# A change to a kernel

A Trainium2 kernel in raw Bass. Each change is traced through the code before it is run; then its result is given, and at the end why.

## The inputs

From the reference program:

~~~python
D_MODEL = 1024
BATCH = 1
SEQ = 512
DEPTH = 1
GLA_HEADS = 4
GLA_DK = 64
GLA_DV = 128
GLA_GATE_RANK = 16
GLA_GATE_TEMP = 16.0
GLA_CHUNK = 64
SWA_HEADS = 8
SWA_KV_HEADS = 2
SWA_HEAD_DIM = 64
SWA_WINDOW = 128
SWA_BLOCK = 128
PEER_HEADS = 8
PEER_N_KEYS = 128
PEER_N_EXPERTS = PEER_N_KEYS * PEER_N_KEYS
PEER_QUERY_DIM = 256
PEER_TOPK = 16
PEER_TOKEN_BLOCK = 128
RMS_EPS = 1e-6
GLA_QK_WIDTH = GLA_HEADS * GLA_DK
GLA_WIDTH = GLA_HEADS * GLA_DV
SWA_WIDTH = SWA_HEADS * SWA_HEAD_DIM
SWA_KV_WIDTH = SWA_KV_HEADS * SWA_HEAD_DIM
MIX_WIDTH = GLA_WIDTH + SWA_WIDTH
IN_WIDTH = 2 * GLA_QK_WIDTH + GLA_WIDTH + GLA_GATE_RANK + GLA_WIDTH + SWA_WIDTH + 2 * SWA_KV_WIDTH
CHUNK = 64
QBLK = 128
MIX_WIDTH_2 = D_MODEL
DIFF_QK_DIM = 64
DIFF_V_DIM = 2 * DIFF_QK_DIM
DIFF_HEADS = (MIX_WIDTH_2 // 2) // DIFF_V_DIM
SB_DIM = 64
SB_HEADS = (MIX_WIDTH_2 // 2) // SB_DIM
NUM_BUCKETS = 32
MAX_DISTANCE = 128
D_FF = ((8 * D_MODEL + 3 * 256 - 1) // (3 * 256)) * 256
EPS = 1e-6
def setup_inputs(seed=0):
    out = dict(first_inputs(seed))
    for name, value in second_inputs(seed + 1).items():
        if name != "x":
            out[name + "_2"] = value
    return out
def setup_inputs(seed=0):
    import zlib
    import numpy as np
    out = dict(_drawn_inputs(seed))
    spreads = {}
    factors = {'norm1_g': 5.772,
     'norm2_g': 8.0,
     'b_gla_alpha': 6.88,
     'gla_norm_g': 8.0,
     'swa_norm_g': 22.091,
     'q_norm_w_2': 2.971,
     'k_norm_w_2': 3.002,
     'lambda_q1_2': 7.538,
     'lambda_k1_2': 6.396,
     'lambda_q2_2': 194.56,
     'diff_out_norm_w_2': 2.878,
     'swa_sinks': 8.0,
     'lambda_k2_2': 64.0,
     'sb_out_norm_w_2': 3.68,
     'norm2_w_2': 2.775}
    for name, (base, spread) in spreads.items():
        noise = np.random.default_rng([zlib.crc32(name.encode()), seed]).standard_normal(out[name].shape)
        drawn = base * np.exp(spread * noise) if base else spread * noise
        out[name] = __import__('jax').numpy.asarray(drawn.astype(out[name].dtype))
    for name, factor in factors.items():
        out[name] = (out[name] * factor).astype(out[name].dtype)
    return out
~~~

## The kernel

This version passes the check below. Parts that the changes do not touch are left out, as marked.

~~~python
import numpy as np
import concourse.bass as bass
from concourse import mybir
from contextlib import ExitStack
from itertools import chain
F32 = mybir.dt.float32
F32R = mybir.dt.float32r
I32 = mybir.dt.int32
U32 = mybir.dt.uint32
ALU = mybir.AluOpType
ACT = mybir.ActivationFunctionType
AX_X = mybir.AxisListType.X
P = 128
S = 512
D = 1024
KD = D // P
TB = S // P
# ... lines 18 to 23 left out
PEER_H, N_KEYS, TOPK, QDIM = 8, 128, 16, 256
SLOTS = PEER_H * TOPK
# ... lines 26 to 43 left out
class Chain:
    def __init__(self, eng, sem):
        self.eng, self.sem, self.n, self.base = eng, sem, 0, 0
# ... lines 47 to 51 left out
    def link(self, ins):
        self.then(ins)
        self.sync()
class Kernel:
    def __init__(self, nc, ctx, ins, out):
        self.nc, self.ctx, self.i, self.out, self.tag = nc, ctx, ins, out, ""
        self.ps = [ctx.enter_context(nc.psum_tensor(f"ps{b}", [P, 512], F32)) for b in range(8)]
        self.pass_sem = ctx.enter_context(nc.semaphore("passed"))
        self.sems = []
    def sb(self, ctx, name, shape, dt=F32):
        return ctx.enter_context(self.nc.sbuf_tensor(name + self.tag, shape, dt))
    def sem(self, name):
        self.sems.append(self.nc.alloc_semaphore(name=name + self.tag))
# ... lines 65 to 72 left out
def mm(nc, out, lhsT, rhs, first=True, last=True):
# ... lines 74 to 78 left out
class Norm:
    def __init__(self, K, name, src, dst, dim, gains, ones, bank, rs, shifts=None, post=None):
        self.K, self.src, self.dst, self.dim, self.gains = K, src, dst, dim, gains
        self.ones, self.bank, self.rs, self.shifts, self.post = ones, bank, rs, shifts, post
        self.s_sq = K.sem(name + "_squared")
        self.s_sum = K.sem(name + "_summed")
        self.s_root = K.sem(name + "_root")
        self.s_inv = K.sem(name + "_inverse")
        self.s_out = K.sem(name + "_scaled")
        self.s_shift = K.sem(name + "_shifted") if shifts else None
# ... lines 89 to 116 left out
class Columns:
    def __init__(self, K, ctx, name, src, raw=3, split=3):
        self.K, self.src, self.RAW, self.SPLIT = K, src, raw, split
        self.raw = [K.sb(ctx, f"{name}_raw{r}", [P, D]) for r in range(raw)]
        self.hi = [K.sb(ctx, f"{name}_high{r}", [P, D], F32R) for r in range(split)]
        self.lo = [K.sb(ctx, f"{name}_low{r}", [P, D], F32R) for r in range(split)]
        self.s_land = [K.sem(f"{name}_landed{r}") for r in range(raw)]
        self.s_hi, self.s_lo, self.s_used = (K.sem(f"{name}_{n}") for n in ("high", "low", "used"))
# ... lines 125 to 138 left out
    def lows(self, pool, first=0, last=None):
# ... lines 140 to 143 left out
    def turned(self, pe, n, bank, x, cols=P, ready=None):
        hi, lo = (t[n % self.SPLIT][:, :].rearrange("p (k c) -> p k c", k=KD) for t in (self.hi, self.lo))
# ... lines 146 to 151 left out
    def rows(self, pe, n, banks, k0, x):
        nc = self.K.nc
        hi, lo = (t[n % self.SPLIT][:, :].rearrange("p (k c) -> p k c", k=2) for t in (self.hi, self.lo))
# ... lines 155 to 164 left out
def stage_front(K):
    nc, I = K.nc, K.i
    QK, A, RQ, KS, VS, VG = 0, 4, 5, 13, 15, 16
    with ExitStack() as ctx:
        w = Columns(K, ctx, "in1", [I["w_in_1"][n] for n in range(VG + KD // 2)])
        hi = K.sb(ctx, "h_high", [P, KD, S], F32R)
        lo = K.sb(ctx, "h_low", [P, KD, S], F32R)
# ... lines 172 to 191 left out
        s_pool, s_cst, s_dve = K.sem("pool_consts"), K.sem("dve_consts"), K.sem("front_dve")
# ... lines 193 to 212 left out
        def _(sp):
# ... lines 214 to 235 left out
            sp.dma_start(K.grow[:, :], I["b_ada"][0, 5 * D:6 * D].partition_broadcast(P)).then_inc(s_bg, 16)
# ... lines 237 to 239 left out
        def _(pool):
            n = 0
            def step(ins):
                nonlocal n
# ... lines 244 to 250 stand in the diff
            step(pool.affine_select(out=K.tri[:, :], in_=K.tri[:, :], compare_op=ALU.is_ge, fill=0.0,
                                    base=0, pattern=[[-1, P]], channel_multiplier=1))
            step(pool.affine_select(out=K.sbmask[:, :], in_=K.sbmask[:, :], compare_op=ALU.is_gt, fill=0.0,
# ... lines 254 to 277 left out
        def _(act):
# ... lines 279 to 295 left out
            act.dma_start(K.sinkb[:, :], I["swa_sinks"][0].partition_broadcast(P)).then_inc(s_small, 16)
# ... lines 297 to 299 left out
            for k in range(0, KD, 2):
                act.wait_ge(s_xt, k + 1)
                act.copy(K.xres[:, k, :], K.ps[k % 4][:, :]).then_inc(s_xe, 1)
# ... lines 303 to 330 left out
            w.high(act, VG + w.SPLIT)
            act.wait_ge(s_small, 32)
# ... lines 333 to 339 stand in the diff
                for b in range(TB):
                    last = nc.tensor.transpose(K.ps[k % 4][:, b * P:(b + 1) * P],
                                               xs[:, b, k * P:(k + 1) * P], K.ident[:, :])
# ... lines 343 to 346 left out
            nc.tensor.transpose(K.ps[4][:, 0:P], vecs, K.ident[:, :]).then_inc(s_vt, 1)
# ... lines 348 to 397 left out
        def _(dve):
# ... lines 399 to 406 left out
            def sums(first, last, mods, ring, landed, acc, done, step):
                for m in range(first, last):
# ... lines 409 to 413 left out
                    else:
                        dve.wait_ge(done, m - step + 1)
                        ins = dve.scalar_tensor_tensor(out=part, in0=wt, scalar=K.cact[:, k:k + 1], in1=part,
                                                       op0=ALU.mult, op1=ALU.add)
                    ins.then_inc(done, 1)
# ... lines 419 to 429 left out
            for k in range(KD):
# ... lines 431 to 433 left out
                dve.tensor_tensor(lo[:, k, :], K.hT[:, k, :], hi[:, k, :].bitcast(F32), ALU.subtract).then_inc(s_hl, 1)
            ch.link(dve.tensor_tensor(lamrhs[0:64, 0:1], K.vecT[0:64, V_LAMQ:V_LAMQ + 1],
                                      K.vecT[0:64, V_LAMK:V_LAMK + 1], ALU.mult))
            dve.tensor_tensor(lamrhs[64:128, 1:2], K.vecT[64:128, V_LAMQ:V_LAMQ + 1],
# ... lines 438 to 444 stand in the diff
            dve.tensor_tensor(si[:, :], si[:, :], ti[:, :], ALU.bitwise_xor).then_inc(s_cst, 1)
# ... lines 446 to 453 stand in the diff
            dve.wait_ge(s_z, 1)
            for t in range(2):
                dve.tensor_scalar(K.zT[:, t, :], K.ps[2 + 5 * t][:, :], K.vecT[:, V_BAL + t:V_BAL + t + 1], None,
                                  ALU.add).then_inc(s_ze, 1)
            rest(11, 17)
# ... lines 459 to 465 stand in the diff
            for g in range(SWA_KV):
# ... lines 467 to 475 left out
            dve.tensor_copy(K.vs[:, 1:TB + 1, :], K.ps[2][:, :].rearrange("p (a b) -> p a b", a=TB)).then_inc(s_vr, 1)
# ... lines 477 to 489 left out
class Gla:
    LEVEL, FIRST = 11.0, 6.0
    def __init__(self, K, ctx, end):
        self.K, self.end = K, end
# ... lines 494 to 511 left out
    def at(self, n):
        return self.FIRST + self.LEVEL * n
# ... lines 514 to 516 left out
        NL, K, ee, e1 = len(LEVELS), self.K, self.ee, self.e1
# ... lines 518 to 556 left out
        NL, K, bT, ee, qe, ke = len(LEVELS), self.K, self.bT, self.ee, self.qe, self.ke
        zv = K.zT[:, :, :].rearrange("p a b -> p (a b)")
        q, k = K.qkT[:, 0:2, :], K.qkT[:, 2:4, :]
        ch = Chain(dve, self.s_dve)
# ... lines 561 to 576 left out
        ch.link(dve.scalar_tensor_tensor(out=zv, in0=zv, scalar=0.0, in1=ee[0][:, :], op0=ALU.min, op1=ALU.subtract))
# ... lines 578 to 644 left out
        NL, K, qe, ke = len(LEVELS), self.K, self.qe, self.ke
# ... lines 646 to 695 left out
class Swa:
    STEPS = [(b, t) for t in range(SWA_H // 2) for b in range(TB)]
    STEP = 7.5
    def __init__(self, K, ctx, end):
        self.K, self.end = K, end
        self.sc = [K.sb(ctx, f"swa_s{i}", [P, 2, 256]) for i in range(2)]
        self.pr = [K.sb(ctx, f"swa_p{i}", [P, 2, 256]) for i in range(2)]
        self.pT = [K.sb(ctx, f"swa_pT{i}", [P, 512]) for i in range(2)]
        self.nm = [K.sb(ctx, f"swa_negmax{i}", [P, 2]) for i in range(2)]
        self.sm = [K.sb(ctx, f"swa_sum{i}", [P, 2]) for i in range(2)]
        self.es = [K.sb(ctx, f"swa_sink{i}", [P, 2]) for i in range(2)]
        self.oT = K.sb(ctx, "swa_o", [P, 4, S])
        rs = K.sb(ctx, "swa_rs", [P, S])
        self.s_dve, self.s_neg, self.s_r = K.sem("swa_dve"), K.sem("swa_sinks_negated"), K.sem("swa_inverse")
        self.s_s, self.s_b, self.s_m, self.s_e, self.s_n, self.s_t, self.s_te, self.s_o, self.s_oe = (
            K.sem("swa_" + n) for n in ("scores", "biased", "negmax", "exps", "probs", "turned", "turned_copied", "out", "out_copied"))
        self.norm = Norm(K, "swan", [self.oT[:, k, :] for k in range(4)], [K.mixT[:, 4 + k, :] for k in range(4)], 512,
                         [K.vecT[:, V_SWAG + k:V_SWAG + k + 1] for k in range(4)], K.ones[:, :], K.ps[4][:, :], rs[:, :])
    def at(self, i):
        return 4.0 + self.STEP * i
    def pe(self, pe):
        K, nc, n = self.K, self.K.nc, len(self.STEPS)
# ... lines 718 to 763 left out
    def dve(self, dve):
        K, n = self.K, len(self.STEPS)
        ch = Chain(dve, self.s_dve)
        sc, nm, sm, es, pr = self.sc, self.nm, self.sm, self.es, self.pr
        def first(i):
            b, t = self.STEPS[i]
            h0 = 4 * (t // 2) + t % 2
            heads = slice(h0, h0 + 3, 2)
# ... lines 772 to 799 left out
        K, n = self.K, len(self.STEPS)
# ... lines 801 to 868 left out
        first = min(live, key=lambda e: (e[0], e[1]))
# ... lines 870 to 877 left out
class Plan:
    def __init__(self):
        self.us = 0.0
    def take(self, lengths):
        at = []
        for n in lengths:
            at.append(self.us)
            self.us += n
        return at + [self.us]
class Gather:
    G, DIAGS, HG = 2, 4, 4
    FIRST = ((0, 2), (2, 2), (4, 4))
    LATER = ((0, 4), (4, 4))
    def __init__(self, K, ctx, blocks, rows, start, us, banks, ring, share=0, own=0):
        self.K, self.blocks, self.start, self.us, self.banks = K, blocks, start, us, banks
        self.n = len(blocks) * SLOTS
        HG, RING = self.HG, ring
# ... lines 895 to 902 left out
        self.cand = K.sb(ctx, "route_cand", [P, HG, TOPK, TOPK])
# ... lines 904 to 919 left out
        self.s_dve, self.s_d, self.s_e, self.s_idx, self.s_gate = (
            K.sem(n) for n in ("route_dve", "route_diff", "route_exp", "indices_ready", "gates_ready"))
        self.s_land = [K.sem(f"rows_landed{r}") for r in range(RING)]
# ... lines 923 to 926 left out
        self.groups = [(r, h0, nh) for r in range(len(blocks)) for h0, nh in (self.LATER if r else self.FIRST)]
    def at(self, n):
        return self.start + self.us * n
# ... lines 930 to 943 left out
        K = self.K
# ... lines 945 to 956 left out
        K = self.K
# ... lines 958 to 962 left out
        K = self.K
# ... lines 964 to 974 left out
    def route(self, dve, ch, i):
        K, (r, h0, HG) = self.K, self.groups[i]
        tb, w = self.blocks[r], HG * TOPK
        halves = [(h, c) for h in range(HG) for c in range(2)]
        m, mi, cand, ci = self.m[:, 0:HG], self.mi[:, 0:HG], self.cand[:, 0:HG], self.ci[:, 0:HG]
# ... lines 980 to 1042 left out
        ch.link(dve.scalar_tensor_tensor(out=idxf, in0=e12[:, 0, :], scalar=float(N_KEYS),
                                         in1=e12[:, 1, :], op0=ALU.mult, op1=ALU.add))
# ... lines 1045 to 1050 left out
    def dve(self, dve):
        K, G = self.K, self.G
        ch = Chain(dve, self.s_dve)
# ... lines 1054 to 1061 left out
        def add(n):
            b, s = divmod(n, SLOTS)
            v, x = self.ring[:, n % self.RING, D:2 * D], self.w[:, s:s + 1]
            dve.wait_ge(self.s_w, n + 1)
            if s < self.share:
                if n > self.share:
                    dve.wait_ge(self.s_y, 4 * b)
                ins = dve.tensor_scalar(self.acc[:, :], v, x, None, ALU.mult)
            else:
                dve.wait_ge(self.s_own, (n - self.alone) // self.share)
                ins = dve.scalar_tensor_tensor(out=self.acc[:, :], in0=v, scalar=x, in1=self.acc[:, :],
                                               op0=ALU.mult, op1=ALU.add)
            ins.then_inc(self.s_own, 1)
# ... lines 1075 to 1101 left out
        for place, _, b, s in queue:
            n = b * SLOTS + s
            yield place
            if s == 0:
                routing, done = nxt < len(self.groups), 0
# ... lines 1107 to 1139 left out
        K, G = self.K, self.G
# ... lines 1141 to 1194 left out
class BiasRows:
    def __init__(self, K, ctx, at, after):
        self.K, self.at, self.after = K, at, after
        self.row = K.sb(ctx, "bias_row", [P, DIFF_H, 640])
        self.s_row, self.s_rd = K.sem("bias_rows"), K.sem("bias_rows_stored")
        self.runs = bucket_runs()
    def dve(self, dve):
        for n, (b, lo, hi) in enumerate(self.runs):
            yield self.at + 3.0 * n
            for sem, value in self.after if n == 0 else ():
                dve.wait_ge(sem, value)
            dve.tensor_copy(self.row[:, :, lo:hi], self.K.relb[:, b * DIFF_H:(b + 1) * DIFF_H].unsqueeze(2)
                            .to_broadcast([P, DIFF_H, hi - lo])).then_inc(self.s_row, 1)
# ... lines 1208 to 1213 left out
class Weights:
    KK = 2
# ... lines 1216 to 1253 stand in the diff
        hi, lo = self.hi[n % self.SPLIT], self.lo[n % self.SPLIT]
        pe.wait_ge(self.s_lo, n + 1)
        for kk in range(self.KK):
# ... lines 1257 to 1262 left out
class Turn:
    def __init__(self, K, name, src, dst, banks, gains, at):
        self.K, self.src, (self.hi, self.lo), self.banks, self.gains, self.at = K, src, dst, banks, gains, at
        self.nb = len(src)
        self.s_t, self.s_h, self.s_l = K.sem(name + "_turned"), K.sem(name + "_high"), K.sem(name + "_low")
# ... lines 1268 to 1270 left out
    def pe(self, pe, ready):
        yield self.at
        for sem, value in ready:
            pe.wait_ge(sem, value)
# ... lines 1275 to 1279 left out
    def act(self, act):
        yield self.at
        for k in range(KD):
            act.wait_ge(self.s_t, k + 1 + (k + 1) % 2)
            act.activation(self.hi[:, k, :], self.bank(k), ACT.Copy, scale=self.gains[k]).then_inc(self.s_h, 1)
# ... lines 1285 to 1293 left out
class Norm2:
    def __init__(self, K, name, x, un, at, fin=None, lag=0.0):
        self.K, self.x, self.un, self.at, self.fin, self.nb, self.lag = K, x, un, at, fin, len(x), lag
        self.ss = K.sb(K.phase, name + "_sums", [P, 2, self.nb])
        self.s_act, self.s_dve = K.sem(name + "_on_act"), K.sem(name + "_on_dve")
        self.roots = self.nb + 1
        self.added = (self.s_dve, 1 + self.nb)
        self.done = (self.s_act, self.roots * (1 if fin is None else 2) + self.nb)
    def act(self, act, ready):
# ... lines 1303 to 1305 left out
        for b in range(nb):
            for sem, value in ready(b):
                act.wait_ge(sem, value)
            act.activation(self.un[:, b, :], self.x[b], ACT.Square, accum_out=self.ss[:, 0, b:b + 1]).then_inc(self.s_act, 1)
        act.wait_ge(self.s_act, nb)
        act.activation(self.ss[:, 0, :], self.ss[:, 0, :], ACT.Sqrt, **root).then_inc(self.s_act, 1)
        if self.fin is not None:
            yield self.at + 2 * self.lag
            for b in range(nb):
                act.wait_ge(self.s_dve, 1 + b + 1)
                act.activation(self.un[:, b, :], self.x[b], ACT.Square, accum_out=self.ss[:, 1, b:b + 1]).then_inc(self.s_act, 1)
# ... lines 1317 to 1320 left out
        act.wait_ge(self.s_dve, 1 if self.fin is None else nb + 2)
        for b in range(nb):
            act.activation(self.un[:, b, :], self.x[b], ACT.Copy, scale=self.ss[:, r, b:b + 1]).then_inc(self.s_act, 1)
    def dve(self, dve, ready=()):
# ... lines 1325 to 1330 left out
        for sem, value in ready:
            dve.wait_ge(sem, value)
        for b in range(self.nb):
            dve.scalar_tensor_tensor(out=self.x[b], in0=self.x[b], scalar=self.ss[:, 0, b:b + 1], in1=self.fin,
                                     op0=ALU.mult, op1=ALU.mult).then_inc(self.s_dve, 1)
        yield self.at + 3 * self.lag
# ... lines 1337 to 1345 stand in the diff
        self.ch = None
    def squares(self, act, i, bank):
        if i >= 2:
            act.wait_ge(self.s_sum, i - 1)
        act.activation(self.sq[i % 2][:, :], bank, ACT.Square).then_inc(self.s_sq, 1)
    def root(self, act, i):
        act.wait_ge(self.s_sum, i + 1)
        ss = self.ss[i % 2][:, :]
        act.activation(ss, ss, ACT.Sqrt, scale=1.0 / self.group, bias=self.K.eps[:, 0:1]).then_inc(self.s_root, 1)
# ... lines 1355 to 1360 left out
    def scale(self, dve, i, bank, out):
# ... lines 1362 to 1366 left out
        dve.tensor_tensor(out.rearrange("p (a b) -> p a b", b=self.group), bank.rearrange("p (a b) -> p a b", b=self.group),
                          ss[:, :].unsqueeze(2).to_broadcast([P, self.n, self.group]), ALU.mult).then_inc(self.s_out, 1)
class In2:
    ORDER = ("dq", "dk", "sq", "sk", "dv", "sv")
    TILE = {"dq": 0, "dk": 1, "dv": 2, "sq": 3, "sk": 4, "sv": 5}
    def __init__(self, K, W, plan, half, h, nat, one=False):
        self.K, self.W, self.h, self.half, self.nat, self.one = K, W, h, half, nat, one
# ... lines 1374 to 1380 stand in the diff
            K.sem("in2_" + n) for n in ("rows_copied", "values_copied", "turned", "turned_copied"))
    def bank(self, n, b):
# ... lines 1383 to 1385 left out
    def pe(self, pe):
        for n in range(6):
            for c in range(self.CH):
                yield self.at[n * self.CH + c]
                if n == 0 and c == 0:
                    pe.wait_ge(self.h.s_l, KD)
                if c == 0 and n in (2, 3):
                    pe.wait_ge(self.gn.s_out, (n - 1) * self.nb)
# ... lines 1394 to 1401 left out
    def turn(self, pe, n):
        for b in range(self.nb):
            if n < 2:
                pe.wait_ge(self.gn.s_out, n * self.nb + b + 1)
# ... lines 1406 to 1413 left out
    def act(self, act):
        for n in range(6):
# ... lines 1416 to 1426 left out
            if n < 4:
                yield self.at[(n + 1) * self.CH + self.CH - 2] + 0.1
                for b in range(self.nb):
                    act.wait_ge(self.s_t, n * self.nb + b + 1)
                    dst = (self.half.dqT, self.half.dkT, self.half.sqT, self.half.skT)[n](b)
                    src = self.K.ps[4 + b][:, :].rearrange("p (a b) -> p a b", b=P)
# ... lines 1433 to 1452 left out
    def done(self):
        return [(self.s_te, 4 * self.nb), (self.s_val, 2 * self.nb)]
class Diff:
    def __init__(self, K, plan, half, ready, bias, banks, turn_ready=(), values_ready=()):
        self.K, self.half, self.ready, self.bias, self.banks = K, half, ready, bias, banks
        self.turn_ready, self.values_ready = turn_ready, values_ready
        nb = self.nb = half.nb
        w = (half.b0 + nb) * P
        self.E = E = 2 if w <= 256 else 1
        self.per = DIFF_H // E
        self.steps = [(b, E * j) for b in range(nb) for j in range(self.per)]
        self.us = half.diff_us
        self.at = plan.take([half.diff_us] * len(self.steps) + [half.tail_us])
        self.sc = [K.sb(K.phase, f"d_s{i}", [P, 2, E, w]) for i in range(2)]
        self.pT = [K.sb(K.phase, f"d_pT{i}", [P, E, w]) for i in range(2)]
        self.nm = [K.sb(K.phase, f"d_negmax{i}", [P, 2, E]) for i in range(2)]
        self.sm = [K.sb(K.phase, f"d_sum{i}", [P, 2, E]) for i in range(2)]
        self.gn = GroupNorm(K, "d_norm", 128)
        self.deep = len(banks["s"]) // 2
        self.s_dve, self.s_s, self.s_b, self.s_m, self.s_e, self.s_n, self.s_t, self.s_te, self.s_o = (
            K.sem("d_" + n) for n in ("dve", "scores", "biased", "negmax", "exps", "attn", "turned", "turned_copied", "out"))
# ... lines 1474 to 1519 left out
        for sem, value in self.ready:
# ... lines 1521 to 1533 left out
        ch = Chain(dve, self.s_dve)
# ... lines 1535 to 1580 left out
    def act(self, act):
# ... lines 1582 to 1592 left out
        def copies(i):
# ... lines 1594 to 1597 left out
            act.copy(self.pT[i % 2][:, :, 0:w], self.turned(i)).then_inc(self.s_te, 1)
# ... lines 1599 to 1616 left out
    def done(self):
        return [(self.gn.s_out, self.nb)]
class Stick:
    PAIRS = ((0, 2), (1, 3), (4, 6), (5, 7))
    def __init__(self, K, plan, half, ready, banks):
        self.K, self.half, self.ready, self.banks = K, half, ready, banks
        self.nb, self.b0, self.b1 = half.nb, half.b0, half.b0 + half.nb
        self.steps = [(j, kb) for j in range(4) for kb in reversed(range(self.b1))]
        self.n = len(self.steps)
        self.us, self.deep = half.stick_us, half.deep
        self.at = plan.take([half.stick_us] * (self.n + 3) + [half.tail_us])
        q = 2 * self.nb * P
        self.z = [K.sb(K.phase, f"sb_z{i}", [P, q]) for i in range(4)]
        self.t1 = [K.sb(K.phase, f"sb_ln{i}", [P, q]) for i in range(2)]
# ... lines 1631 to 1637 stand in the diff
                                       "weights", "out"))
    def off(self, kb):
# ... lines 1640 to 1646 left out
    def pe(self, pe):
# ... lines 1648 to 1680 left out
        for sem, value in self.ready:
            pe.wait_ge(sem, value)
        done = 0
# ... lines 1684 to 1693 left out
    def act(self, act):
        NK = self.b1
        def copy(i):
            j, kb = self.steps[i]
            act.wait_ge(self.s_z, i + 1)
            if i >= 4:
                act.wait_ge(self.s_t2, i - 3)
            w = 2 * self.width(kb)
            act.activation(self.z[i % 4][:, 0:w], self.K.ps[self.banks["z"][i % 2]][:, 0:w], ACT.Copy,
                           scale=HD ** -0.5).then_inc(self.s_zc, 1)
# ... lines 1704 to 1735 left out
        ch = Chain(dve, self.s_dve)
# ... lines 1737 to 1788 left out
    def done(self):
        return [(self.gn.s_out, self.nb)]
class Out2:
    def __init__(self, K, W, plan, half, mix, banks):
# ... lines 1793 to 1799 stand in the diff
            for c in range(self.CH):
                yield self.at[n * self.CH + c]
                if n == 0 and c == 0:
                    pe.wait_ge(self.mix.s_l, KD)
# ... lines 1804 to 1813 left out
class Ffn:
    G = D_FF // 256
    def __init__(self, K, W, plan, half, h, up, acc):
        self.K, self.W, self.half, self.h, self.up, self.acc, self.nb = K, W, half, h, up, acc, half.nb
        self.CH = KD // W.KK
        lengths, tiles, self.order = [], [], []
        for g in range(self.G + 1):
# ... lines 1821 to 1835 stand in the diff
        w = self.nb * P
        self.silu = [K.sb(K.phase, f"ffn_silu{b}", [P, 256]) for b in range(self.nb)]
        self.prod = [K.sb(K.phase, f"ffn_prod{b}", [P, 256]) for b in range(self.nb)]
        self.hi = [K.sb(K.phase, f"ffn_high{i}", [P, 2, w], F32R) for i in range(2)]
        self.lo = [K.sb(K.phase, f"ffn_low{i}", [P, 2, w], F32R) for i in range(2)]
        self.s_silu, self.s_prod, self.s_t, self.s_hi, self.s_lo, self.s_x = (
            K.sem("ffn_" + n) for n in ("silu", "product", "turned", "high", "low", "added"))
        self.s_gated, self.s_out = K.sem("ffn_gated"), K.sem("rows_stored")
# ... lines 1844 to 1847 left out
    def tiles(self):
# ... lines 1849 to 1854 left out
        return max(n for (kind, i, c), _, n in self.tiles() if kind == "up" and i == g) + 1
    def pe(self, pe):
        for (kind, g, c), place, n in self.tiles():
            yield place
            if kind == "up":
                if n == self.first:
                    pe.wait_ge(self.h.s_l, KD)
                if c == 0 and self.free(g) > 0:
                    pe.wait_ge(self.s_lo, self.free(g))
# ... lines 1864 to 1897 left out
    def dve(self, dve):
        for (kind, g, c), place, n in self.tiles():
# ... lines 1900 to 1910 left out
            elif kind == "turn":
                yield place + 0.1 + 0.8 * self.lag
                for b in range(self.nb):
                    dve.wait_ge(self.s_hi, g * self.nb + b + 1)
                    hi = self.hi[g % 2][:, :, b * P:(b + 1) * P]
                    dve.tensor_tensor(self.lo[g % 2][:, :, b * P:(b + 1) * P],
                                      self.bank(g, b)[:, 0:256].rearrange("p (a b) -> p a b", b=P), hi.bitcast(F32),
                                      ALU.subtract).then_inc(self.s_lo, 1)
        yield self.at[-1]
        for c in range(2):
            dve.wait_ge(self.W.s_used, self.down_done(self.G - 1) - 1 + c)
            for b in range(self.nb):
                x = self.half.x[b][:, c * 512:(c + 1) * 512]
                dve.tensor_tensor(x, x, self.K.ps[self.acc[c * self.nb + b]][:, :], ALU.add).then_inc(self.s_x, 1)
# ... lines 1925 to 1933 left out
class Tail:
    G, CH = 4, 4
    def __init__(self, K, W, plan, b0, x, split, keep, us, gap, before=None, prompt=0):
        self.K, self.W, self.b0, self.x, self.nb, self.prompt = K, W, b0, x, 2, prompt
# ... lines 1938 to 1944 stand in the diff
            self.at_p += plan.take([us] * self.CH)[:self.CH]
# ... lines 1946 to 1952 stand in the diff
        self.at_s = [self.rowed(j) + 2.2 if j < prompt else self.at_p[self.CH * (j + 2)] for j in range(self.G - 1)]
        self.scored = [a + 0.6 for a in self.at_s] + [self.end]
        self.mix = K.mixT[:, :, b0 * P:(b0 + 2) * P]
# ... lines 1956 to 1979 left out
    def mod_rows(self, eng, after):
        for sem, value in after:
            eng.wait_ge(sem, value)
        for dst, r in ((self.gate1, 0), (self.shift2, 1), (self.g2, 2)):
            eng.dma_start(dst, self.K.mod_dram[r].partition_broadcast(P)).then_inc(self.s_rows, 16)
    def sp(self, sp, after=()):
        K = self.K
# ... lines 1987 to 2001 left out
        nc, W = self.K.nc, self.W
# ... lines 2003 to 2049 left out
    def places(self):
        at, n = self.at_p, self.G * self.CH
# ... lines 2052 to 2128 left out
    def add(self, dve, n, b):
        x = self.x[b][:, 512 * n:512 * n + 512]
        dve.wait_ge(self.s_gated, 4 * self.i + 2 * n + b + 1)
        dve.tensor_tensor(x, x, self.bank(n, b), ALU.add).then_inc(self.s_x, 1)
    def done(self):
        return [(self.s_sc[0], self.G), (self.s_sc[1], self.G)] + [
            (self.s_st[b], 16 * self.G) for b in range(2) if not self.direct(b)]
class Half:
    def __init__(self, K, ctx, b0, nb, before, diff_us, stick_us, tile_us, tail_us, lag=0.0, deep=2):
        self.K, self.b0, self.nb, self.before = K, b0, nb, before
        self.diff_us, self.stick_us, self.tile_us, self.tail_us = diff_us, stick_us, tile_us, tail_us
        self.lag, self.deep = lag, deep
        w = nb * P
        self.dkx = K.sb(ctx, "dkT", [P, DIFF_H, w])
        self.skx = K.sb(ctx, "skT", [P, SB_H // 2, w])
        self.dvx = K.sb(ctx, "dv_rows", [P, nb, 512])
        self.svx = K.sb(ctx, "sv_rows", [P, nb, 512])
    def place(self, ctx, x, queries):
        K, nb = self.K, self.nb
        self.loads, self.x = False, x
        mixed = K.mixT[:, :, :].rearrange("p k c -> p (k c)")
        self.mix = mixed[:, 0:nb * D].rearrange("p (b d) -> p b d", b=nb)
# ... lines 2151 to 2155 left out
        K, nb = self.K, self.nb
# ... lines 2157 to 2159 left out
    def sp(self, sp, at=-30.0, after=()):
        K = self.K
        yield at
        for sem, value in after:
# ... lines 2164 to 2168 left out
    def dve(self, dve, at=60.0):
# ... lines 2170 to 2182 left out
    def sq(self, j):
# ... lines 2184 to 2199 left out
def stage_first(K, half, x):
    nc, nb = K.nc, half.nb
# ... lines 2202 to 2215 stand in the diff
            tail_a = Tail(K, W, plan, 0, x[0:2], split, keep, 2.8, 14.0, None, 2)
            plan.us = g.at(13)
            tail_b = Tail(K, W, plan, 2, x[2:4], split, keep, 9.0, 14.0, tail_a)
            tail_a.sw = g.sw
            g.tails = [tail_a, tail_b]
        plan.us = begin
        with ExitStack() as c2:
# ... lines 2223 to 2225 left out
            with ExitStack() as K.phase:
# ... lines 2227 to 2229 left out
                t1 = Turn(K, "in2_rows", [un[:, b, :] for b in range(nb)], split, four,
# ... lines 2231 to 2236 left out
            with ExitStack() as K.phase:
                stick = Stick(K, plan, half, diff.done(), {"z": (0, 1), "r": (2, 3), "o": (4, 5)})
        K.phase = c1
        split = [K.sb(c1, f"turned_{n}", [P, KD, nb * P], F32R) for n in ("high", "low")]
        at = plan.take([half.tail_us])
        t2 = Turn(K, "mix", [half.mix[:, b, :] for b in range(nb)], split, four,
                  [K.diffw[:, 0:1]] * 4 + [K.vecT[:, V_SBN:V_SBN + 1]] * 4, at[0])
        o2 = Out2(K, W, plan, half, t2, (4, 5, 0, 1))
        at = plan.take([half.tail_us, half.tail_us])
        n2 = Norm2(K, "norm_ffn", half.x, un, at[0])
# ... lines 2247 to 2264 stand in the diff
                sp.dma_start(kraw[:, c, :], K.i[f"peer_keys_{c + 1}"][0]).then_inc(s_keys, 16)
        def rows_in(pool):
# ... lines 2267 to 2270 left out
            for n in range(2):
                pool.dma_start(K.mod_dram[2 * n:2 + n].rearrange("r (k p) -> (r k) p", p=P),
                               kraw[0:16 - 8 * n, n, :]).then_inc(s_mod, 16)
# ... lines 2274 to 2284 left out
        def copy_keys(act):
# ... lines 2286 to 2288 left out
            for n in range(2):
                act.copy(kraw[0:16 - 8 * n, n, :], K.ps[5][0:16 - 8 * n, n * P:(n + 1) * P]).then_inc(s_kc, 1)
        def constants(sp):
            yield begin - 60.0
            for sem, value in tail_b.done():
                sp.wait_ge(sem, value)
            sp.wait_ge(bias.s_rd, 16)
            sp.dma_start(fin, K.i["final_g"].partition_broadcast(P)).then_inc(s_fin, 16)
# ... lines 2297 to 2322 left out
def stage_half(K, half, x):
    nc, nb = K.nc, half.nb
# ... lines 2325 to 2331 stand in the diff
        with ExitStack() as K.phase:
            split = [K.sb(K.phase, f"in2_turned_{n}", [P, KD, nb * P], F32R) for n in ("high", "low")]
            t1 = Turn(K, "in2_rows", [un[:, b, :] for b in range(nb)], split, four,
# ... lines 2335 to 2339 left out
        with ExitStack() as K.phase:
            stick = Stick(K, plan, half, diff.done() + p2.done(), {"z": (0, 1), "r": (2, 3), "o": (4, 5)})
        K.phase = ctx
        split = [K.sb(ctx, f"turned_{n}", [P, KD, nb * P], F32R) for n in ("high", "low")]
        at = plan.take([half.tail_us])
        t2 = Turn(K, "mix", [half.mix[:, b, :] for b in range(nb)], split, four,
                  [K.diffw[:, 0:1]] * 4 + [K.vecT[:, V_SBN:V_SBN + 1]] * 4, at[0])
        o2 = Out2(K, W, plan, half, t2, (4, 5, 0, 1))
        at = plan.take([half.tail_us, half.tail_us])
# ... lines 2349 to 2351 left out
        ffn = Ffn(K, W, plan, half, t3, (4, 5, 6, 7), (0, 1, 2, 3))
# ... lines 2353 to 2377 left out
    K.idx = [K.sb(ctx, f"expert_idx{i}", [P, SLOTS], U32) for i in range(2)]
    K.gate = [K.sb(ctx, f"expert_gate{i}", [P, SLOTS]) for i in range(2)]
    x = [K.sb(ctx, f"x_rows{i}", [P, D])[:, :] for i in range(TB)]
    first = Half(K, ctx, 0, 2, None, 16.0, 11.0, 4.2, 8.0, 4.2, 1)
    K.tag = "_a"
    stage_first(K, first, x)
    K.recycle()
    K.tag = "_b"
    stage_half(K, Half(K, ctx, 2, 2, first, 4.0, 3.0, 2.8, 6.0), x[2:4])
def build(nc, I, out):
    with ExitStack() as ctx:
        K = Kernel(nc, ctx, I, out)
        K.x_rows = nc.dram_tensor("x_rows_dram", (TB, P, D), F32, kind="Internal").ap()
        K.mod_dram = nc.dram_tensor("mod_rows_dram", (3, D), F32, kind="Internal").ap()
        K.s_dram = nc.dram_tensor("s_dram", (TB, P, 2 * PEER_H, P), F32, kind="Internal").ap()
        K.uv = I["peer_uv"]
# ... lines 2394 to 2400 stand in the diff
        K.iota = K.sb(ctx, "iota", [P, P])
        K.vecT = K.sb(ctx, "vecT", [P, P])
        K.modT = K.sb(ctx, "modT", [P, 48])
        K.g1 = K.sb(ctx, "g1", [P, KD])
        K.g2 = K.sb(ctx, "g2", [P, KD])
        K.lam = K.sb(ctx, "lam", [P, 1])
# ... lines 2407 to 2434 left out
_INS = ["x", "c_columns", "w_ada", "b_ada", "norm1_g", "norm2_g", "w_in_1", "w_gla_alpha", "b_gla_alpha", "gla_norm_g",
        "swa_sinks", "swa_norm_g", "w_out_1", "w_peer_q", "peer_keys_1", "peer_keys_2", "peer_uv", "final_g",
        "norm1_w_2", "w_in_2", "q_norm_w_2", "k_norm_w_2", "lambda_q1_2", "lambda_k1_2", "lambda_q2_2",
        "lambda_k2_2", "diff_out_norm_w_2", "sb_out_norm_w_2", "w_out_2", "norm2_w_2", "w_gu",
        "w_down_2", "rel_bias_2"]
# ... lines 2440 to 2445 stand in the diff
    import numpy as _np
    import concourse.bacc as _bacc
    from concourse import mybir as _mybir
    from concourse.bass_utils import run_bass_kernel_spmd as _run
    nc = _bacc.Bacc("TRN2", target_bir_lowering=False, num_devices=1)
# ... lines 2451 to 2457 stand in the diff
    rank = _np.concatenate([w[:, COL_A:COL_A + RANK], _np.zeros((D, P - RANK), w.dtype)], axis=1)
    inputs["w_in_1"] = _np.concatenate(
        [_columns(_np, _np.concatenate([w[:, COL_QK:COL_QK + 512], rank, w[:, COL_RQ:COL_RQ + 1024], *keys,
                                        w[:, COL_VS:COL_VS + P]], axis=1)),
         _tiles(_np, w[:, COL_VG:COL_VG + 512]).reshape(-1, P, D)])
# ... lines 2463 to 2472 stand in the diff
        ins[name] = nc.dram_tensor(f"in_{name}_dram", a.shape, _mybir.dt.from_np(a.dtype), kind="ExternalInput").ap()
    out = nc.dram_tensor("out_0_dram", (1, S, D), F32, kind="ExternalOutput").ap()
# ... lines 2475 to 2477 left out
~~~

## The check

Each version is built for the chip and then run in the instruction-level simulator with its race detector on. The run must end, and the outputs must be finite and agree with the reference within bounds. A version can fail by a data race, a semaphore race, a deadlock, NaN or inf, wrong values, a read of memory that it has not written, or a refusal by the build. The simulator fills memory that was never written with NaN and refuses most reads of bytes that still belong to an earlier tile.

## Change 1, to the kernel above

~~~diff
--- before.py
+++ after.py
@@ -244,7 +244,7 @@
                 n += 1
                 ins.then_inc(s_pool, 1)
                 pool.wait_ge(s_pool, n)
-            for t in (K.ident, K.ones2, K.tri, K.sbmask, K.sbneg):
+            for t in (K.ident, K.tri, K.sbmask, K.sbneg):
                 step(pool.memset(t[:, :], 1.0 if t is K.tri or t is K.sbmask else 0.0))
             step(pool.affine_select(out=K.ident[:, :], in_=K.ident[:, :], compare_op=ALU.not_equal, fill=1.0,
                                     base=0, pattern=[[-1, P]], channel_multiplier=1))
@@ -333,7 +333,7 @@
         @block.tensor
         def _(pe):
             pe.wait_ge(s_x, 16)
-            pe.wait_ge(s_pool, 6)
+            pe.wait_ge(s_pool, 5)
             for k in range(KD):
                 if k >= 4:
                     pe.wait_ge([s_xe, s_xd][k % 2], (k - 4) // 2 + 1)
@@ -438,7 +438,7 @@
                               K.vecT[64:128, V_LAMK:V_LAMK + 1], ALU.mult).then_inc(s_lp, 1)
             dve.wait_ge(nm.s_sum, 1)
             rest(0, 8)
-            dve.wait_ge(s_pool, 13)
+            dve.wait_ge(s_pool, 12)
             for h in range(SWA_H):
                 ch.then(dve.tensor_scalar(K.swab[:, h, :], dist, -(2.0 ** -(h + 1)), None, ALU.mult))
             ch.sync()
@@ -446,8 +446,6 @@
             dve.wait_ge(s_le, 1)
             ch.link(dve.tensor_tensor(K.lam[:, :], lame[:, 0:1], lame[:, 1:2], ALU.subtract))
             ch.link(dve.tensor_scalar(K.lam[:, :], K.lam[:, :], LAMBDA_INIT, None, ALU.add))
-            ch.link(dve.memset(K.ones2[0:64, 0:64], 1.0))
-            ch.link(dve.memset(K.ones2[64:128, 64:128], 1.0))
             dve.wait_ge(w.s_used, A + 1)
             dve.tensor_copy(K.alrT[:, :], K.ps[A % 2][0:RANK, :]).then_inc(s_ed, 1)
             rest(8, 11)
@@ -459,7 +457,7 @@
             ch.link(dve.memset(K.scanmask[:, :], 1.0))
             ch.link(dve.memset(K.scanmask[:, 0:S:P], 0.0))
             ch.link(dve.tensor_scalar(K.diffw[:, :], K.vecT[:, V_DOUT:V_DOUT + 1], 1.0 - LAMBDA_INIT, None, ALU.mult))
-            dve.wait_ge(s_pool, 16)
+            dve.wait_ge(s_pool, 15)
             for n, t in enumerate([2 * hs for hs in LEVELS] + [1]):
                 ch.link(dve.tensor_scalar(K.lmask[:, n, :], si[:, :], float(t), None, ALU.is_lt))
             rest(17, 28)
@@ -1216,38 +1214,41 @@
     def __init__(self, K, ctx, raw, split, us):
         self.K, self.us, self.src, self.at = K, us, [], []
         self.RAW, self.SPLIT, self.LEAD = raw, split, split - 1
-        self.raw = [K.sb(ctx, f"w_raw{r}", [P, self.KK, 512]) for r in range(self.RAW)]
+        self.raw = [K.sb(ctx, f"w_raw{r}", [P, 2 * self.KK, 512]) for r in range(self.RAW)]
         self.hi = [K.sb(ctx, f"w_high{r}", [P, self.KK, 512], F32R) for r in range(self.SPLIT)]
         self.lo = [K.sb(ctx, f"w_low{r}", [P, self.KK, 512], F32R) for r in range(self.SPLIT)]
         self.s_land = [K.sem(f"weights_landed{r}") for r in range(self.RAW)]
         self.s_hi, self.s_lo, self.s_used = K.sem("weights_high"), K.sem("weights_low"), K.sem("weights_used")
-    def add(self, tiles, places):
-        first = len(self.src)
-        self.src += tiles
+    def add(self, pairs, places):
+        first = len(self.at)
+        assert len(places) == 2 * len(pairs)
+        self.src += pairs
         self.at += places
         return first
     def loads(self, sp):
-        for n, src in enumerate(self.src):
-            yield self.at[n] - 20.0
-            if n >= self.RAW:
-                sp.wait_ge(self.s_lo, n - self.RAW + 1)
-            sp.dma_start(self.raw[n % self.RAW][:, :, :], src).then_inc(self.s_land[n % self.RAW], 16)
+        for m, src in enumerate(self.src):
+            yield self.at[2 * m] - 20.0
+            if m >= self.RAW:
+                sp.wait_ge(self.s_lo, 2 * (m - self.RAW + 1))
+            sp.dma_start(self.raw[m % self.RAW][:, :, :], src).then_inc(self.s_land[m % self.RAW], 16)
+    def tile(self, n):
+        return self.raw[n // 2 % self.RAW][:, self.KK * (n % 2):self.KK * (n % 2 + 1), :]
     def place(self, n):
         return max(self.at[n - self.LEAD], self.at[n] - 15.0) if n >= self.LEAD else self.at[0] - 5.0
     def highs(self, act):
-        for n in range(len(self.src)):
+        for n in range(len(self.at)):
             yield self.place(n)
-            act.wait_ge(self.s_land[n % self.RAW], 16 * (n // self.RAW + 1))
+            act.wait_ge(self.s_land[n // 2 % self.RAW], 16 * (n // 2 // self.RAW + 1))
             if n >= self.SPLIT:
                 act.wait_ge(self.s_used, n - self.SPLIT + 1)
-            act.copy(self.hi[n % self.SPLIT][:, :, :], self.raw[n % self.RAW][:, :, :]).then_inc(self.s_hi, 1)
+            act.copy(self.hi[n % self.SPLIT][:, :, :], self.tile(n)).then_inc(self.s_hi, 1)
     def lows(self, eng, first=0, last=None):
-        for n in range(first, len(self.src) if last is None else last):
+        for n in range(first, len(self.at) if last is None else last):
             yield self.place(n)
             if n == first and n:
                 eng.wait_ge(self.s_lo, n)
             eng.wait_ge(self.s_hi, n + 1)
-            eng.tensor_tensor(self.lo[n % self.SPLIT][:, :, :], self.raw[n % self.RAW][:, :, :],
+            eng.tensor_tensor(self.lo[n % self.SPLIT][:, :, :], self.tile(n),
                                self.hi[n % self.SPLIT][:, :, :].bitcast(F32), ALU.subtract).then_inc(self.s_lo, 1)
     def product(self, pe, n, rows, banks, k0, first, last):
         nc = self.K.nc
@@ -1337,9 +1338,9 @@
         dve.wait_ge(self.s_act, 2 * self.roots)
         dve.reciprocal(self.ss[:, 1, :], self.ss[:, 1, :]).then_inc(self.s_dve, 1)
 class GroupNorm:
-    def __init__(self, K, name, group):
+    def __init__(self, K, name, group, room=None):
         self.K, self.n, self.group = K, 512 // group, group
-        self.sq = [K.sb(K.phase, f"{name}_sq{i}", [P, 512]) for i in range(2)]
+        self.sq = room or [K.sb(K.phase, f"{name}_sq{i}", [P, 512]) for i in range(2)]
         self.ss = [K.sb(K.phase, f"{name}_ss{i}", [P, 512 // group]) for i in range(2)]
         self.s_sq, self.s_sum, self.s_root, self.s_out, self.s_dve = (
             K.sem(f"{name}_{n}") for n in ("squares", "sums", "roots", "normed", "dve"))
@@ -1374,7 +1375,7 @@
         self.nb = half.nb
         self.CH = KD // W.KK
         self.at = plan.take([W.us] * (6 * self.CH) + [half.tail_us])
-        self.first = W.add([K.i["w_in_2"][self.TILE[t], c] for t in self.ORDER for c in range(self.CH)],
+        self.first = W.add([K.i["w_in_2"][self.TILE[t], c] for t in self.ORDER for c in range(self.CH // 2)],
                            self.at[:6 * self.CH])
         self.gn = GroupNorm(K, "qk", 64)
         self.s_copy, self.s_val, self.s_t, self.s_te = (
@@ -1631,7 +1632,7 @@
         self.t2 = [K.sb(K.phase, f"sb_x{i}", [P, q]) for i in range(2)]
         self.soft = [K.sb(K.phase, f"sb_sp{i}", [P, self.b1, q]) for i in range(self.deep)]
         self.a = [K.sb(K.phase, f"sb_a{i}", [P, self.b1, q]) for i in range(self.deep)]
-        self.gn = GroupNorm(K, "sb_norm", 64)
+        self.gn = GroupNorm(K, "sb_norm", 64, self.t1)
         self.s_dve, self.s_act = K.sem("sb_dve"), K.sem("sb_act")
         self.s_z, self.s_zc, self.s_nz, self.s_ln, self.s_sp, self.s_r, self.s_t2, self.s_a, self.s_pv = (
             K.sem("sb_" + n) for n in ("scores", "scores_copied", "negabs", "log", "softplus", "sums", "exponents",
@@ -1793,7 +1794,7 @@
         self.K, self.W, self.half, self.mix, self.banks, self.nb = K, W, half, mix, banks, half.nb
         self.CH = KD // W.KK
         self.at = plan.take([W.us] * (2 * self.CH))
-        self.first = W.add([K.i["w_out_2"][n, c] for n in range(2) for c in range(self.CH)], self.at[:2 * self.CH])
+        self.first = W.add([K.i["w_out_2"][n, c] for n in range(2) for c in range(self.CH // 2)], self.at[:2 * self.CH])
         self.s_x = K.sem("out2_added")
     def pe(self, pe):
         for n in range(2):
@@ -1821,15 +1822,14 @@
             if g < self.G:
                 for c in range(self.CH):
                     self.order.append(("up", g, c))
-                    tiles.append(K.i["w_gu"][g, c])
+                tiles += [K.i["w_gu"][g, c] for c in range(self.CH // 2)]
             if g:
                 self.order.append(("down", g - 1, 0))
-                tiles.append(K.i["w_down_2"][0, g - 1])
+                tiles.append(K.i["w_down_2"][g - 1])
             if g < self.G:
                 self.order.append(("turn", g, 0))
             if g:
                 self.order.append(("down", g - 1, 1))
-                tiles.append(K.i["w_down_2"][1, g - 1])
         self.lag = half.lag
         self.at = plan.take([0.6 if o[0] == "turn" else W.us for o in self.order] + [4.0])
         self.first = W.add(tiles, [p for p, o in zip(self.at, self.order) if o[0] != "turn"])
@@ -1938,7 +1938,7 @@
         (self.hi, self.lo), (self.qr, self.qT, self.st, self.kT) = split, keep
         self.gap, self.us = gap, us
         self.at_o = plan.take([us] * (2 * self.CH))
-        self.first_o = W.add([K.i["w_out_1"][n, c] for n in range(2) for c in range(self.CH)], self.at_o[:2 * self.CH])
+        self.first_o = W.add([K.i["w_out_1"][n, c] for n in range(2) for c in range(self.CH // 2)], self.at_o[:2 * self.CH])
         self.at_n = plan.take([gap, gap])
         self.at_p = []
         for j in range(self.G):
@@ -1946,7 +1946,7 @@
             if j < prompt:
                 plan.take([4.0])
         self.at_p += plan.take([us / 2] * 4)
-        self.first = W.add([K.i["w_peer_q"][j, c] for j in range(self.G) for c in range(self.CH)],
+        self.first = W.add([K.i["w_peer_q"][j, c] for j in range(self.G) for c in range(self.CH // 2)],
                            self.at_p[:self.G * self.CH])
         self.end = self.at_p[-1]
         self.at_t = [self.rowed(j) + 1.0 if j < prompt else self.at_p[self.CH * (j + 1) + 2] for j in range(self.G - 1)]
@@ -2202,14 +2202,14 @@
     with ExitStack() as c1:
         half.place(c1, x[0:nb], False)
         g = Gather(K, c1, list(range(TB)), x, 0.0, 2.6, (6, 7), 8, 4, 3)
-        W, plan, un = Weights(K, c1, 3, 2, half.tile_us), Plan(), half.mix
+        W, plan, un = Weights(K, c1, 2, 2, half.tile_us), Plan(), half.mix
         begin = g.at(nb * SLOTS + 4)
         four = [K.ps[j][:, :] for j in range(4)]
         s_keys, s_kt, s_kc, s_mod = (K.sem(n) for n in ("keys_landed", "keys_turned", "keys_copied", "mod_rows_stored"))
         K.s_xin = [K.sem(f"x_in_landed{i}") for i in range(2)]
         with ExitStack() as K.phase:
             split = [K.sb(K.phase, f"tail_turned_{n}", [P, KD, nb * P], F32R) for n in ("high", "low")]
-            kraw, kT = (K.sb(K.phase, n, [P, 2, P]) for n in ("keys_raw", "keysT"))
+            kraw, kT = g.acc[:, 0:2 * P].rearrange("p (c k) -> p c k", c=2), K.sb(K.phase, "keysT", [P, 2, P])
             keep = K.sb(K.phase, "query_rows", [P, 2, 512]), K.sb(K.phase, "queriesT", [P, 4, nb * P]), \
                 K.sb(K.phase, "scores_out", [P, 2, 512]), kT
             plan.us = -90.0
@@ -2247,18 +2247,18 @@
         t3 = Turn(K, "ffn_rows", [un[:, b, :] for b in range(nb)], split, four,
                   [K.vecT[:, V_N22 + k:V_N22 + k + 1] for k in range(KD)], at[1])
         ffn = Ffn(K, W, plan, half, t3, (4, 5), (0, 1, 2, 3))
-        later = K.sb(c1, "final_rows", [P, D])
+        later = g.cand[:, :, :, :].rearrange("p h a b -> p (h a b)")
         s_later = K.sem("final_rows_landed_again")
         spare = half.spare.rearrange("p (b d) -> p b d", b=nb)
         ahead = [Norm2(K, f"norm_in2_{b}", [x[b]], spare[:, b - nb:b - nb + 1, :],
-                       max(g.at((b + 1) * SLOTS + 8), ffn.at[0] + 20.0) if b < TB - 1 else g.at(TB * SLOTS + 2), later[:, :],
+                       max(g.at((b + 1) * SLOTS + 8), ffn.at[0] + 20.0) if b < TB - 1 else g.at(TB * SLOTS + 2), later,
                        2.6 if b < TB - 1 else 0.0) for b in range(nb, TB)]
         block = c1.enter_context(nc.Block())
         def rows_again(sp):
             yield ffn.at[0] + 8.0
-            for sem, value in stick.done() + [(t2.s_l, KD)]:
+            for sem, value in stick.done() + [(t2.s_l, KD), (g.s_idx, len(g.groups))]:
                 sp.wait_ge(sem, value)
-            sp.dma_start(later[:, :], K.i["final_g"].partition_broadcast(P)).then_inc(s_later, 16)
+            sp.dma_start(later, K.i["final_g"].partition_broadcast(P)).then_inc(s_later, 16)
         def before(sp):
             yield -200.0
             for c in range(2):
@@ -2325,7 +2325,7 @@
     with ExitStack() as ctx:
         half.place(ctx, x, True)
         half.place_queries(ctx)
-        W, plan = Weights(K, ctx, 4, 3, half.tile_us), Plan()
+        W, plan = Weights(K, ctx, 2, 3, half.tile_us), Plan()
         un = half.spare.rearrange("p (b d) -> p b d", b=nb)
         four = [K.ps[j][:, :] for j in range(4)]
         at = plan.take([half.tail_us])
@@ -2394,7 +2394,6 @@
         K.b_dram = nc.dram_tensor("b_dram", (DIFF_H, P, 640), F32, kind="Internal").ap()
         K.ident = K.sb(ctx, "ident", [P, P])
         K.ones = K.sb(ctx, "ones", [P, P])
-        K.ones2 = K.sb(ctx, "ones2", [P, P])
         K.tri = K.sb(ctx, "tri", [P, P])
         K.sbmask = K.sb(ctx, "sbmask", [P, P])
         K.sbneg = K.sb(ctx, "sbneg", [P, P])
@@ -2440,6 +2439,9 @@
 def _tiles(_np, w):
     r, c = w.shape
     return w.reshape(r // 256, 2, 128, c // 512, 512).transpose(3, 0, 2, 1, 4)
+def _pairs(_np, w):
+    r, c = w.shape
+    return w.reshape(r // 512, 4, 128, c // 512, 512).transpose(3, 0, 2, 1, 4)
 def _columns(_np, w):
     return w.reshape(KD, P, -1, P).transpose(2, 1, 0, 3).reshape(-1, P, D)
 def kernel(**inputs):
@@ -2451,7 +2453,7 @@
     arrays, ins = {}, {}
     inputs["peer_uv"] = _np.concatenate([inputs.pop("peer_u")[0], inputs.pop("peer_v")[0]], axis=1)
     gate, up = inputs.pop("w_gate_2")[0], inputs.pop("w_up_2")[0]
-    inputs["w_gu"] = _tiles(_np, _np.concatenate([gate.reshape(D, -1, 256), up.reshape(D, -1, 256)], axis=2).reshape(D, -1))
+    inputs["w_gu"] = _pairs(_np, _np.concatenate([gate.reshape(D, -1, 256), up.reshape(D, -1, 256)], axis=2).reshape(D, -1))
     inputs["c_columns"] = inputs.pop("c")[0].reshape(KD, P).T
     w = inputs.pop("w_in")[0]
     keys = [w[:, COL_KS + 64 * (g // 2):COL_KS + 64 * (g // 2) + 64] for g in range(2 * SWA_KV)]
@@ -2463,10 +2465,11 @@
     heads = [64 * h + d for g in range(SWA_KV) for e in range(2) for h in (4 * g + e, 4 * g + 2 + e) for d in range(64)]
     inputs["swa_norm_g"] = inputs["swa_norm_g"][:, heads]
     wo = inputs.pop("w_out")[0]
-    inputs["w_out_1"] = _tiles(_np, _np.concatenate([wo[0:512], wo[512:][heads]]))
-    inputs["w_peer_q"] = _tiles(_np, inputs["w_peer_q"][0])
-    for name in ("w_in_2", "w_out_2", "w_down_2"):
-        inputs[name] = _tiles(_np, inputs[name][0])
+    inputs["w_out_1"] = _pairs(_np, _np.concatenate([wo[0:512], wo[512:][heads]]))
+    inputs["w_peer_q"] = _pairs(_np, inputs["w_peer_q"][0])
+    for name in ("w_in_2", "w_out_2"):
+        inputs[name] = _pairs(_np, inputs[name][0])
+    inputs["w_down_2"] = inputs["w_down_2"][0].reshape(-1, 2, 128, 2, 512).transpose(0, 2, 3, 1, 4).reshape(-1, 128, 4, 512)
     for name in _INS:
         a = _np.ascontiguousarray(inputs[name])
         arrays[f"in_{name}_dram"] = a
~~~

### Trace

1. Hunks in order.
- `stage_front`, Pool: `K.ones2` leaves the memset tuple; `s_pool` loses one increment.
- PE waits `s_pool` 5 instead of 6; DVE waits 12 and 15 instead of 13 and 16.
- DVE loses two `ones2` memsets linked on `ch`.
- `Weights`: `raw` becomes [P, 4, 512] and holds a pair of tiles; `loads`, `highs`, `lows` are re-indexed; `tile(n)` is new.
- `GroupNorm` gets `room`; `Stick` passes `self.t1`.
- `In2`, `Out2`, `Ffn`, `Tail` add pairs.
- `stage_first`: raw 3 to 2, `kraw` moves into `g.acc`, `later` moves into `g.cand`, and `rows_again` also waits on `s_idx`.
- `stage_half`: raw 4 to 2. `K.ones2` allocation goes.
- Host: `_pairs`, and a new layout for `w_down_2`.

2. Pool counts. Before: five memsets plus the `ident` affine_select gave 6 at the PE wait. Now four memsets plus that select give 5. The removed step precedes every other one, so 13 to 12 and 16 to 15 name the same instructions as before. The Pool's own waits use `n`, which follows. The removed memsets each carried their own link; the neighbours are the `lam` link before and `dve.wait_ge(w.s_used, A + 1)` after. The `tensor_copy` to `alrT` does not touch `lam`. No printed line reads `ones2`; left-out lines cannot be judged.

3. Does the ring of pairs protect its slots? Tile n lives in `raw[n // 2 % 2]`. First half:
- m=0 and 1 load with no wait.
- m=2 overwrites slot 0 (tiles 0, 1) and waits `s_lo` >= 2, so both lows are done.
- m=3 waits 4, covering tiles 2 and 3.
- m=10 waits 18, covering tiles 16 and 17 of pair 8.

Each low waits for `s_hi` of its tile, so the ACT read is covered as well. The landing wait for tile 4 is 16 * (2 // 2 + 1) = 32 on slot 0; for tile 21 it is slot 0, 16 * 6 = 96, the sixth load of that slot. The skill's DMA page warns against two in-flight DMAs sharing a semaphore. Here load m+2 is issued only after load m was consumed, so that cannot happen.

4. Can SP block on a load that PE needs something behind? First half: the old load of tile 2m waited `s_lo` >= 2m - 2; the new one waits 2(m - 1), the same value at the same place, `at[2m] - 20`. The odd loads disappear, which only removes waits. Second half: old 2m - 3, new 2m - 2, one tile stricter. Pair 3 (tiles 6, 7) waits `s_lo` >= 4; the low of tile 3 needs its high, which waits `s_used` >= 1, so tile 0 must be multiplied, and that needs `h.s_l`. SP therefore stalls from about `at[0] - 3.2` until the turn ends. Tiles 0 to 3 were loaded by pairs 0 and 1, so PE has its weights. The printed `Half.sp` place is -30, ahead of this load. Later, pair 14 waits for tile 25's low, whose pair 12 is already issued. The weight pipeline has no cycle of its own.

5. Parity: `tile` assumes each pair starts at an even n. With `KK` = 2, `CH` is 4. Counts are Tail 8 and 16, In2 24, Out2 8, all even. Ffn: `D_FF` is 2816, G = 11. Group g=0 adds four places and two pairs; g=1 to 10 adds four ups and two downs against two pairs plus one; g=11 adds two downs and one pair. That is 66 places and 33 pairs, so the assert holds. Each down pair follows an even number of places, so column 0 is even and column 1 odd.

6. Host layouts. `_pairs` yields [column block, 512-row block, 128, 4, 512]; pair c, half e, kk is row block 4c + 2e + kk. Old tile 2c + e had row block 2(2c + e) + kk, the same. `w_down_2`: reshape (11, 2, 128, 2, 512), transposed to (g, p, column, kk, 512), then 4 = 2 * column + kk. `tile` takes 0:2 for column 0 and 2:4 for column 1, as `w_down_2[0, g]` and `[1, g]` did. `w_peer_q` gives four column blocks, `w_in_2` six, and `w_gu` keeps 256 gate plus 256 up per g.

7. Is `room=self.t1` shape-safe and free? q = 2 * nb * P = 512 with nb = 2 in both halves, so t1[i] is [P, 512] like `sq`. `squares` for i = 0 and 1 has no wait of its own on t1. The last user of t1 is the log-to-softplus path. Steps run kb downwards, so the last is (3, 0), and key block 0 contributes to both query blocks. A finished output bank needs the weights of that step, by the semaphore names log, softplus, sums, exponents, weights. The reads of both t1 buffers lie upstream of that product, if the softplus of the last step feeds it. Most of lines 1648 to 1788 are left out, so the exact readers are not visible. `t1` is created before `gn`.

8. `kraw` in `g.acc`: [P, 256] of acc, rearranged to [P, 2, 128]; the indexing `kraw[0:16 - 8 * n, n, :]` still holds. Could `add` overwrite it while the two stores to `mod_dram` still read it? `add` waits `s_w`, which needs gathered rows, hence indices, tail scores, `gate1`, `shift2` and `g2`, hence `mod_rows`, which reads rows 0 to 2 of `mod_dram`. Those rows come from both stores; `mod_rows` waits its `after` first. The PE transposes of the keys feed `kT`, needed by the same scores. The skill states that the full DMA increment means the data has landed, so the reads are over as well. The chain closes it. Other writers of acc in left-out lines are not visible.

9. `later` in `g.cand`: [P, 4, 16, 16] is 1024 elements, equal to D. The last reader is routing; the printed route ends in `idxf` after the candidates, and the DMA waits `(g.s_idx, len(g.groups))` = 3 + 2 * 3 = 9. The increment itself is left out; the value fits one per group.

Can that wait hang SP? `begin` = 2.6 * 260 = 676. In2 takes about 109, Diff 72, Stick 129, Out2 34, and the tails 40, which puts `ffn.at[0]` near 1059 and the DMA near 1067. Both routing groups of block 3 run on DVE during block 2, which ends at 2.6 * 384 = 998. Routing therefore precedes on the DVE queue, with nothing behind SP's 1067 item needed for it. No cycle.

10. Space. First half: raw goes from 12288 to 16384 bytes, `ones2` frees 512, the tail phase frees 1024, Stick frees 4096 and the late `final_rows` 4096. Net: tail +2560, Diff +3584, Stick -512, end -512. Stick's printed buffers (24576 before the old squares) exceed Diff's 12288 by far in the same scope. Second half: raw stays 16384, Stick shrinks. The total cannot be formed.

11. Weighing. No printed line gives a fault. The riskiest new access is the write of `acc` by `add` over `kraw`, closed by `dve.wait_ge(self.s_w, n + 1)` through the mod rows; next is ACT's square into t1, resting on the final product. What remains is unseen: users of `ones2`, readers of t1 and cand, and room in the tail phase. The forecast is a pass.

Verdict before the run: it passes the check (chance of passing: 82 in 100).

### Result

The version passed the check. It also gave the right result on a Trainium2 chip.

## Why change 1 passed

A near version deadlocked:

~~~text
DeadlockException: Deadlock detected!
simulate(): machine quiescent with 17 timeline(s) still parked — deadlock:
  core 0 I-119: parked on SemWait { wait: SyncWait { sync_type: semaphore, id: 141, ant_name: Some("mod2_summed"), wait_mode: sem_ge_imm, wait_value: Some(9), wait_reg: None }, receive_overhead_ns: 0 }
  core 0 I-1212: parked on SemWait { wait: SyncWait { sync_type: semaphore, id: 117, ant_name: Some("pool_consts"), wait_mode: sem_ge_imm, wait_value: Some(13), wait_reg: None }, receive_overhead_ns: 7 }
[cut]
~~~

From that version to this one:

~~~diff
--- before.py
+++ after.py
@@ -334,5 +334,5 @@
         def _(pe):
             pe.wait_ge(s_x, 16)
-            pe.wait_ge(s_pool, 6)
+            pe.wait_ge(s_pool, 5)
             for k in range(KD):
                 if k >= 4:
@@ -439,5 +439,5 @@
             dve.wait_ge(nm.s_sum, 1)
             rest(0, 8)
-            dve.wait_ge(s_pool, 13)
+            dve.wait_ge(s_pool, 12)
             for h in range(SWA_H):
                 ch.then(dve.tensor_scalar(K.swab[:, h, :], dist, -(2.0 ** -(h + 1)), None, ALU.mult))
@@ -458,5 +458,5 @@
             ch.link(dve.memset(K.scanmask[:, 0:S:P], 0.0))
             ch.link(dve.tensor_scalar(K.diffw[:, :], K.vecT[:, V_DOUT:V_DOUT + 1], 1.0 - LAMBDA_INIT, None, ALU.mult))
-            dve.wait_ge(s_pool, 16)
+            dve.wait_ge(s_pool, 15)
             for n, t in enumerate([2 * hs for hs in LEVELS] + [1]):
                 ch.link(dve.tensor_scalar(K.lmask[:, n, :], si[:, :], float(t), None, ALU.is_lt))
~~~

The easiest break was the Pool step count. `for t in (K.ident, K.tri, K.sbmask, K.sbneg)` now makes four increments of `s_pool`, and the `ident` select makes the fifth. So `pe.wait_ge(s_pool, 5)` still waits for the finished identity, and 12 and 15 name the steps that 13 and 16 named, since `ones2` preceded them all.

The near version kept 6, 13 and 16. The message shows a wait on `pool_consts` >= 13 still parked, which is `dve.wait_ge(s_pool, 13)`. The old thirteenth step is now the twelfth. The next Pool step likely stands behind work that needs later DVE output, which closes the cycle; the Pool body is left out and the message is cut. The parked `mod2_summed` >= 9 is likely a consequence. Whether 16 could ever be reached is not shown.

The deciding rule comes from the code: where every increment adds 1, as on `s_pool`, a `wait_ge` threshold is a position in the increment sequence, so removing an early increment lowers every later threshold by one. The message confirms it at 13.

The other edits hold as printed: `sp.wait_ge(self.s_lo, 2 * (m - self.RAW + 1))` frees a raw slot only after both its tiles are split, and `(g.s_idx, len(g.groups))` holds the `later` load.

The trace in hindsight. The forecast was right. Step 2 decided it: four memsets plus one select make 5, and 13 and 16 become 12 and 15. One sentence of step 2 is false: the removed `ones2` memset did not precede every other step, since the `K.ident` memset came before it. It did precede the steps that the three waits name, so the counts stand. Recounted: nine routing groups, 66 Ffn places against 33 pairs, waits of 2, 4 and 18 for pairs 2, 3 and 10, and 16384 raw bytes in both halves. Step 7 rested on left-out readers of `t1`, step 8 partly on left-out parts of the gather chain, and step 9 on the unseen `s_idx` increment. Step 10 placed the Diff and Stick buffers "in the same scope" without the lines that allocate Diff. The pass settles, for this program, the doubts over space and over remaining users of `ones2`; the chip run gave the right result.

To carry over. When a change removes an early step from a counted semaphore sequence, recount every wait on that semaphore, because a threshold left one too high asks for a later step that may itself depend on the waiter.
